# A change to a kernel

A Trainium2 kernel in Tile. Each change is traced through the code before it is run; then its result is given, and at the end why.

## The inputs

From the reference program:

~~~python
D_MODEL = 1024
BATCH = 1
SEQ = 512
DEPTH = 2
GRID_W = 64
CTX_LEN = 256
N_MOD = 9
D_FF = 2816
CONV_DIM = 512
CONV_WIDTH = 31
GDN_HEADS = 4
GDN_DK = 128
GDN_DV = 128
GDN_DIM = GDN_HEADS * GDN_DV
SHORT_CONV = 5
GDN_CHUNK = 64
EVEN_IN = 2 * CONV_DIM + 4 * GDN_DIM + 4 * GDN_HEADS
EVEN_MIX = CONV_DIM + GDN_DIM
S5_DIM = 512
S5_GROUP_CH = 16
S5_GROUPS = S5_DIM // S5_GROUP_CH
S5_STATE = 64
EPS = 1e-6
kernel_name = 'hybrid_conv_deltanet_s5_prefix_trunk'
_first_inputs = setup_inputs
_narrow_inputs = setup_inputs
~~~

The reference program's inputs, by name, type and shape:

~~~text
x: float32 [1, 512, 1024]
c: float32 [1, 1024]
ctx: float32 [1, 256, 1024]
c_ctx: float32 [1024]
w_mod: float32 [2, 1024, 9216]
b_mod: float32 [2, 9216]
norm_g: float32 [2, 3, 1024]
ffn_w13: float32 [2, 2, 1024, 5632]
ffn_w2: float32 [2, 2, 2816, 1024]
final_g: float32 [1024]
e_w_in: float32 [1, 1024, 3088]
e_conv_w: float32 [1, 31, 512]
e_conv_b: float32 [1, 512]
e_cln_g: float32 [1, 512]
e_cln_b: float32 [1, 512]
e_sconv_w: float32 [1, 5, 1536]
e_a_log: float32 [1, 2, 4]
e_dt_bias: float32 [1, 2, 4]
e_onorm_g: float32 [1, 128]
e_w_out: float32 [1, 1024, 1024]
o_w_in: float32 [1, 1024, 512]
o_lam_re: float32 [1, 2, 32, 64]
o_lam_im: float32 [1, 2, 32, 64]
o_log_step: float32 [1, 2, 32]
o_b_re: float32 [1, 2, 32, 64, 16]
o_b_im: float32 [1, 2, 32, 64, 16]
o_c_re: float32 [1, 2, 32, 16, 64]
o_c_im: float32 [1, 2, 32, 16, 64]
o_d: float32 [1, 512]
o_w_out: float32 [1, 512, 2048]
~~~

## The kernel

This version passes the check below. Parts that the changes do not touch are left out, as marked.

~~~python
from contextlib import ExitStack
import concourse.bass as bass
import concourse.tile as tile
from concourse import mybir
from concourse.masks import make_identity
from concourse._compat import with_exitstack
F32 = mybir.dt.float32
F32R = mybir.dt.float32r
I32 = mybir.dt.int32
BF16 = mybir.dt.bfloat16
AF = mybir.ActivationFunctionType
ALU = mybir.AluOpType
P = 128
D = 1024
KD = 8
NX = 512
NCTX = 256
NT = NX + NCTX
FF = 2816
NFC = 22
EPS = 1e-6
# ... lines 22 to 28 stand in the diff
    tc: tile.TileContext,
    x, c, ctxt, c_ctx, w_mod, b_mod, norm_g, ffn_w13, ffn_w2, final_g,
    e_w_in, e_conv_w, e_conv_b, e_cln_g, e_cln_b, e_sconv_w, e_a_log, e_dt_bias, e_onorm_g, e_w_out,
    o_w_in, o_lam_re, o_lam_im, o_log_step, o_b_re, o_b_im, o_c_re, o_c_im, o_d, o_w_out,
    k_mask, k_perm, k_eye,
    out,
):
    nc = tc.nc
    ctx.enter_context(tc.manual_schedule())
    V, SC, GP = nc.vector, nc.scalar, nc.gpsimd
    pools = {}
    def open_pool(key, side="left", bufs=1, name=None):
        pools[key] = tc.tile_pool(name=name or key, bufs=bufs, side=side)
        return pools[key].__enter__()
    def close_pool(key):
        pools.pop(key).__exit__(None, None, None)
    const = ctx.enter_context(tc.tile_pool(name="const", bufs=1))
    wraw = ctx.enter_context(tc.tile_pool(name="wraw", bufs=NRAW))
    wspl = ctx.enter_context(tc.tile_pool(name="wspl", bufs=2))
    psum = ctx.enter_context(tc.tile_pool(name="psum", bufs=7, space=bass.MemoryType.PSUM))
    psum_mod = ctx.enter_context(tc.tile_pool(name="psm", bufs=1, space=bass.MemoryType.PSUM))
    def PS(name):
        return psum.tile([P, 512], F32, tag="ps", name=name)
    ident = const.tile([P, P], F32, name="ident")
    make_identity(nc, ident)
    ones = const.tile([P, P], F32, name="ones")
    nc.vector.memset(ones, 1.0)
    hT = const.tile([P, KD, NT], F32, name="hT")
    XS, CS = slice(0, NX), slice(NX, NT)
    mm = nc.tensor.matmul
# ... lines 59 to 61 left out
    class Job:
        def __init__(self, load, view, shape, split=True):
            self.load, self.view, self.shape, self.split, self.late = load, view, shape, split, False
            load.uses += 1
    def step(fn, *jobs):
        return (fn, list(jobs))
    def run_steps(steps):
        jobs = [j for _, js in steps for j in js]
        loads = [j.load for j in jobs]
# ... lines 71 to 74 left out
                ld.raw = wraw.tile([P, 2048], F32, tag="raw", name=f"raw{st['nl']}")
# ... lines 76 to 80 left out
        def advance(must):
            while st["nj"] < len(jobs):
                j = jobs[st["nj"]]
                if st["nj"] >= must and (j.load.raw is None or (j.split and (st["out"] >= 2 or (j.late and T["hold"])))):
                    return
                st["nj"] += 1
                src = j.view(j.load.raw)
                if not j.split:
# ... lines 89 to 91 left out
                hi = wspl.tile([P] + list(j.shape), F32R, tag="whi", name=f"wh{st['nj']}")
                lo = wspl.tile([P] + list(j.shape), F32R, tag="wlo", name=f"wl{st['nj']}")
                SC.activation(hi, src, AF.Copy)
                V.tensor_tensor(lo, src, hi.bitcast(F32), ALU.subtract)
                j.out = (hi, lo)
# ... lines 97 to 103 left out
        for fn, js in steps:
            used += len(js)
            st["held"] = sum(j.split for j in js)
# ... lines 107 to 109 left out
            for j in js:
                if not j.split:
# ... lines 112 to 133 left out
    def with_bg(steps, gen, n):
        def wrap(fn):
            def f(*w):
                fn(*w)
                for _ in range(n):
                    next(gen, None)
            return f
        return [(wrap(fn) if any(j.split for j in js) else fn, js) for fn, js in steps]
    NP1 = 121
    par = const.tile([P, NP1], F32, name="par")
# ... lines 144 to 148 left out
    eps_c = const.tile([P, 1], F32, name="eps_c")
    V.memset(eps_c, EPS)
    NORM_O, CONVB_O, CLNG_O, CLNB_O, ONORM_O, SCONV_O = 0, 48, 52, 56, 60, 61
    mrow_p = ctx.enter_context(tc.tile_pool(name="mrow", bufs=1))
    np_ = ctx.enter_context(tc.tile_pool(name="norm", bufs=1))
    tmp = ctx.enter_context(tc.tile_pool(name="tmp", bufs=2))
    acc = np_.tile([P, NT + 8], F32, name="acc")
    rst = np_.tile([P, NT + 8], F32, name="rst")
# ... lines 157 to 170 stand in the diff
        SC.activation(dst, src_ps, AF.Abs_reciprocal_sqrt, bias=eps_c, scale=scale)
        V.tensor_scalar(m, src_ps, scale, EPS, ALU.mult, ALU.add)
        V.tensor_tensor(u, dst, dst, ALU.mult)
        V.scalar_tensor_tensor(u, u, -0.5, m, ALU.mult, ALU.mult)
        V.scalar_tensor_tensor(dst, u, 1.5, dst, ALU.add, ALU.mult)
    def stat_pe(z):
        s, _ = STR[z]
        ps = PS("rms")
        mm(ps[:, :s.stop - s.start], ones, acc[:, s], start=True, stop=True)
        return ps
    def stat_fin(z, ps):
        s, _ = STR[z]
        n = s.stop - s.start
        rsqrt_newton(rst[:, s], ps[:, :n], 1.0 / D, n)
    def normalise(l, i, z):
        s, v = STR[z]
        n = s.stop - s.start
        hi, lo = T["xn" + z]
        for k in range(KD):
            t = tmp.tile([P, NX], F32, tag="sq", name=f"nt{k}")[:, :n]
            V.scalar_tensor_tensor(t, hT[:, k, s], gsc[l][:, i, v, k:k + 1], rst[:, s], ALU.mult, ALU.mult)
            sh = modc[l][:, v, 3 * i * 8 + k:3 * i * 8 + k + 1]
            SC.activation(hi[:, k], t, AF.Identity, bias=sh)
# ... lines 194 to 201 stand in the diff
        p = open_pool("gt")
        T["g"] = (p.tile([P, 4, NT], F32R, name="gh"), p.tile([P, 4, NT], F32R, name="gl"))
    def split(hi, lo, src):
        SC.activation(hi, src, AF.Copy)
        V.tensor_tensor(lo, src, hi.bitcast(F32), ALU.subtract)
    def mmk(targets, w, first, last):
        wh, wl = w
        for ps, xh, xl in targets:
            mm(ps, wh, xh, start=first, stop=False)
        for ps, xh, xl in targets:
            mm(ps, wh, xl, start=False, stop=False)
        for ps, xh, xl in targets:
            mm(ps, wl, xh, start=False, stop=last)
    def xk(z, k):
        hi, lo = T["xn" + z]
        return hi[:, k], lo[:, k]
    def banks(names, zs):
        r = {}
        if "x" in zs:
            r["x"] = [PS(n + "x") for n in names]
        if "c" in zs:
            r["c"] = []
            for i, n in enumerate(names):
                if i % 2 == 0:
                    b = PS(n + "c")
# ... lines 227 to 235 left out
    def project_first(ws, z, kouter, M=P):
        r = []
        if kouter:
            for g in range(0, len(ws), 2):
                bk = [PS(f"pf{g}{i}") for i in range(2)]
                n = NX if z == "x" else NCTX
# ... lines 242 to 254 left out
    def mod_steps(l, g):
        nb = 4 if g < 4 else 2
        res = {}
        def mk(k):
            def emit(raw):
                nc.sync.dma_start(raw[:, :nb * 512], w_mod[l, k * P:(k + 1) * P, g * 2048:g * 2048 + nb * 512])
            def fn(raw):
                if k == 0:
                    res["ps"] = psum_mod.tile([P, 512], F32, tag="pmod", name=f"mod{l}{g}")
                for j in range(nb):
                    mm(res["ps"][32 * j:32 * j + 32], cs[:, k, :], raw[:, j * 512:(j + 1) * 512],
                       start=(k == 0), stop=(k == KD - 1))
                if k == KD - 1:
                    res["rt"] = rt = mrow_p.tile([P, 512], F32, tag="rt", name=f"rt{l}{g}")
                    SC.copy(rt[:32 * nb], res["ps"][:32 * nb])
            return step(fn, Job(Load(emit), lambda raw: raw, None, split=False))
        def finish():
            pt = psum_mod.tile([P, 512], F32, tag="pmod", name=f"modt{l}{g}")
            for q in range(4):
                mm(pt[:, q * 8:q * 8 + 2 * nb].rearrange("p (j v) -> p j v", v=2), res["rt"][:32 * nb, q * P:(q + 1) * P],
# ... lines 275 to 279 left out
            for i, n in enumerate((1, 4, 7)):
                if g * 16 <= n * 8 < g * 16 + 16:
                    for v in range(2):
                        V.scalar_tensor_tensor(
                            gsc[l][:, i, v], modc[l][:, v, n * 8:n * 8 + 8], 1.0,
                            par[:, NORM_O + (l * 3 + i) * 8:NORM_O + (l * 3 + i) * 8 + 8], ALU.add, ALU.mult)
# ... lines 286 to 288 left out
        return [mk(k) for k in range(KD)] + [step(finish)]
    def ffn_steps(l, fi, zs, zt, nxt, parts=PARTS):
# ... lines 291 to 294 left out
        def evac(z, gslot, a, b):
            s, _ = STR[z]
            n = s.stop - s.start
            gh, gl = T["g"]
            sa = tmp.tile([P, SAW], F32, tag="sa", name="sa")[:, :n]
            SC.activation(sa, a, AF.Silu)
            V.tensor_tensor(sa, b, sa, ALU.mult)
            SC.activation(gh[:, gslot, s], sa, AF.Copy)
            V.tensor_tensor(gl[:, gslot, s], sa, gh[:, gslot, s].bitcast(F32), ALU.subtract)
# ... lines 304 to 318 left out
        def resid(m, z, ps, lastpart):
            s, v = STR[z]
            V.scalar_tensor_tensor(hT[:, m, s], ps, ml[:, v, gate * 8 + m:gate * 8 + m + 1], hT[:, m, s], ALU.mult, ALU.add)
            if lastpart:
                sq_acc(m, s)
        def gk(z, k):
            s, _ = STR[z]
# ... lines 326 to 395 left out
    dram = ctx.enter_context(tc.tile_pool(name="dram", bufs=1, space=bass.MemoryType.DRAM))
    HW = 918
    CW = 888
    NPOOL = 10
    NPOOL2 = 16
    hD = dram.tile([2, P, HW], F32, name="hD")
    cD = dram.tile([4, P, CW], F32, name="cD")
# ... lines 403 to 407 left out
    nD = dram.tile([4, P, NT], F32, name="nD")
# ... lines 409 to 413 left out
    ORDER = [[4, 5, 0, 1, 2, 3], [5, 4, 3, 2, 1, 0]]
    def open_mixer():
# ... lines 416 to 429 left out
        T["hb"] = [p.tile([P, HW], F32, name=f"hb{i}") for i in range(2)]
        T["ca"] = p.tile([P, CW], F32, name="ca")
        T["cp"] = p.tile([P, CW], F32, name="cp")
# ... lines 433 to 436 left out
    def conv31(m, hb, ca, cp, ct):
        w = lambda j: cwT[:, j * 4 + m:j * 4 + m + 1]
        n = NPOOL if ct is not None else NPOOL2
        pj = list(range(31 - n, 31))
        GP.tensor_scalar(cp, hb[:, pj[0]:pj[0] + CW], w(pj[0]), par[:, CONVB_O + m:CONVB_O + m + 1], ALU.mult, ALU.add)
        V.tensor_scalar(ca, hb[:, 0:CW], w(0), None, ALU.mult)
        yield
        k = 1
        for j in range(1, 31 - n):
            V.scalar_tensor_tensor(ca, hb[:, j:j + CW], w(j), ca, ALU.mult, ALU.add)
            while k < n and k * (31 - n) < j * n:
                if ct is not None:
                    t = ct
                    GP.tensor_scalar(t, hb[:, pj[k]:pj[k] + CW], w(pj[k]), None, ALU.mult)
                else:
                    t = tmp.tile([P, SAW], F32, tag="sa", name="ctt")
                    SC.activation(t, hb[:, pj[k]:pj[k] + CW], AF.Copy, scale=w(pj[k]))
                GP.tensor_tensor(cp, cp, t, ALU.add)
                k += 1
            yield
        while k < n:
            t = tmp.tile([P, SAW], F32, tag="sa", name="ctt")
            SC.activation(t, hb[:, pj[k]:pj[k] + CW], AF.Copy, scale=w(pj[k]))
            GP.tensor_tensor(cp, cp, t, ALU.add)
            k += 1
            yield
        V.tensor_tensor(ca, ca, cp, ALU.add)
        nc.sync.dma_start(cD[m], ca)
        yield
# ... lines 466 to 472 left out
    def even_steps():
        W_in = e_w_in[0]
        def glu_evac(m, a, b):
            if m > 1:
                conv_taps(1000, m - 2)
            hb = T["hb"][m % 2]
            for z in ("x", "c"):
                s, _ = STR[z]
                n = s.stop - s.start
                sa = tmp.tile([P, SAW], F32, tag="sa", name="gl")[:, :n]
# ... lines 483 to 489 left out
            if m < 2:
                T["convq"].append((m, conv31(m, hb, T["ca"], T["cp"], T["ct"])))
            else:
                nc.sync.dma_start(hD[m - 2], hb)
# ... lines 494 to 500 left out
        def glu(m):
            def fn(w):
                bk = project([(lambda a: lambda k: (w[0][:, a, k], w[1][:, a, k]))(a) for a in range(2)], ("x", "c"))
                held_back()
                glu_evac(m, {z: bk[z][0] for z in "xc"}, {z: bk[z][1] for z in "xc"})
            return step(fn, pair_job(W_in, m * P, 512 + m * P, P, KD))
        def qkv(q):
            def fn(w):
                bk = project([(lambda i: lambda k: (w[0][:, k, hs(i)], w[1][:, k, hs(i)]))(i) for i in range(2)], ("x", "c"))
                held_back()
                for i in range(2):
                    t = 2 * q + i
                    cr = tmp.tile([P, SAW], F32, tag="sa", name=f"cr{t}")
                    for o in (0, 514, 772):
                        V.memset(cr[:, o:o + 2], 0.0)
                    SC.copy(cr[:, 2:514], bk["x"][i])
                    SC.copy(cr[:, 516:772], bk["c"][i])
                    cv = acc if t % 2 == 0 else rst
                    wc = lambda j: par[:, SCONV_O + j * 12 + t:SCONV_O + j * 12 + t + 1]
                    V.tensor_scalar(cv[:, 0:770], cr[:, 0:770], wc(0), None, ALU.mult)
                    for j in range(1, 5):
                        V.scalar_tensor_tensor(cv[:, 0:770], cr[:, j:j + 770], wc(j), cv[:, 0:770], ALU.mult, ALU.add)
                    if t < 8:
                        dst = T["qk"][:, t]
                    else:
                        dst = cv
                    SC.activation(dst[:, XS], cv[:, 0:512], AF.Silu)
                    SC.activation(dst[:, CS], cv[:, 514:770], AF.Silu)
                    if t < 8:
                        T["sqq"].append(t)
                    if t >= 8:
                        T["vq"].append((t - 8, cv))
                conv_taps(5)
            return step(fn, cols_job(W_in, 1024 + q * 256, 256, KD))
        def held_back():
            for t in T["sqq"]:
                i, h = t // 4, t % 4
                sq = tmp.tile([P, SAW], F32, tag="sa", name=f"sq{t}")
                SC.activation(sq[:, :NT], T["qk"][:, t], AF.Square)
                pn = PS("sqn")
                for cp in range(6):
                    mm(pn[:, cp:cp + 1], sq[:, cp * P:(cp + 1) * P], ones[:, 0:1], start=True, stop=True)
                V.tensor_scalar(T["nrm"][:, i * 24 + h:i * 24 + 24:4], pn[:, :6], EPS, None, ALU.add)
            T["sqq"].clear()
            for h, cv in T["vq"]:
                to_tokens(cv, [(vD, (lambda h: lambda cp: T["cst"][:, RINV, cp * 8 + h:cp * 8 + h + 1])(h))], h)
            T["vq"].clear()
        def to_tokens(src, outs, col):
            for a, n in ((0, 4), (4, 2)):
                pt = PS("tt")
                for j in range(n):
                    nc.tensor.transpose(pt[:, hs(j)], src[:, (a + j) * P:(a + j + 1) * P], ident)
                for dst, scale in outs:
                    ts = tmp.tile([P, 512], F32, tag="rs_m", name="ts")
                    for j in range(n):
                        SC.activation(ts[:, hs(j)], pt[:, hs(j)], AF.Copy, scale=scale(a + j))
                    nc.sync.dma_start(dst[a:a + n, :, col * P:(col + 1) * P].rearrange("c p f -> p c f"),
                                      ts[:, :n * P].rearrange("p (c f) -> p c f", c=n))
        def gate(q):
            def fn(w):
                bk = project([(lambda i: lambda k: (w[0][:, k, hs(i)], w[1][:, k, hs(i)]))(i) for i in range(2)], ("x", "c"))
                for i in range(2):
                    sa = tmp.tile([P, SAW], F32, tag="sa", name="sg")
                    SC.activation(sa[:, XS], bk["x"][i], AF.Silu)
                    SC.activation(sa[:, CS], bk["c"][i], AF.Silu)
                    nc.sync.dma_start(sgD[2 * q + i], sa[:, :NT])
                conv_taps(11)
            return step(fn, cols_job(W_in, 2560 + q * 256, 256, KD))
        def ab_fn(w):
            bk = project([lambda k: (w[0][:, k], w[1][:, k])], ("x", "c"), M=16)
            held_back()
            ab = tmp.tile([P, SAW], F32, tag="sa", name="abT")
            SC.copy(ab[:16, XS], bk["x"][0][:16])
            SC.copy(ab[:16, CS], bk["c"][0][:16])
            pt = PS("abt")
            for cp in range(6):
                nc.tensor.transpose(pt[:, cp * 16:cp * 16 + 16], ab[:16, cp * P:(cp + 1) * P], ident[:16, :16])
            V.tensor_copy(T["abt"], pt[:, :96].rearrange("p (c f) -> p c f", c=6))
        def exp_acc(dst, src, t):
            SC.activation(dst, src, AF.Exp)
            SC.activation(t, dst, AF.Ln)
            V.tensor_tensor(t, src, t, ALU.subtract)
            V.scalar_tensor_tensor(dst, t, 1.0, dst, ALU.add, ALU.mult)
        def scal1():
# ... lines 585 to 589 left out
            for cp in range(6):
                V.tensor_tensor(c4(z)[:, cp], ab5[:, cp, :, 0], adt[:, 8:16].rearrange("p (d h) -> p d h", d=2), ALU.add)
# ... lines 592 to 608 left out
            for cp in range(6):
                V.scalar_tensor_tensor(S(LA)[:, cp * 8:cp * 8 + 8], z[:, cp * 8:cp * 8 + 8], -1.0, ea, ALU.mult, ALU.mult)
        def scal1b():
            S = lambda i: T["cst"][:, i]
            sc, t = T["scl"], T["small"][:, 2]
            pg = PS("gcum")
            for d in range(2):
                mm(pg[:, d * 24:d * 24 + 24], T["tri"][:, d], c4(S(LA))[:, :, d], start=True, stop=True)
            mm(pg[:, 64:112], ones, S(LA), start=True, stop=True)
            for d in range(2):
                V.tensor_copy(c4(S(G))[:, :, d], pg[:, d * 24:d * 24 + 24].rearrange("p (c h) -> p c h", c=6))
            V.tensor_tensor(t, pg[:, 64:112], S(G), ALU.subtract)
# ... lines 621 to 634 left out
            V.tensor_tensor(sc[:, BRK], S(BETA), S(RK), ALU.mult)
            V.tensor_tensor(sc[:, BRK2], sc[:, BRK], S(RK), ALU.mult)
            V.tensor_tensor(sc[:, KTS], sc[:, KTS], S(RK), ALU.mult)
            V.tensor_tensor(sc[:, RQEG], S(RQ), S(EG), ALU.mult)
        def ktok(h):
            def fn():
                to_tokens(T["qk"][:, 4 + h], [(kD[d], (lambda d: lambda cp: T["scl"][:, KTS, cp * 8 + d * 4 + h:cp * 8 + d * 4 + h + 1])(d)) for d in range(2)], h)
            return step(fn)
# ... lines 643 to 649 stand in the diff
            V.tensor_tensor(w_, r_, r_, ALU.mult)
            V.scalar_tensor_tensor(w_, w_, -0.5, m_, ALU.mult, ALU.mult)
            V.scalar_tensor_tensor(r_, w_, 1.5, r_, ALU.add, ALU.mult)
    def gdn_ticks():
        conv_taps(1000)
        close_pool("mxV")
        close_pool("xnx")
        close_pool("xnc")
        p = open_pool("mxB", side="right")
# ... lines 659 to 665 left out
        wkp = open_pool("work")
# ... lines 667 to 669 left out
        cvs = [wspl.tile([P, 2048], F32, tag=t_, name="cvs") for t_ in ("whi", "wlo")]
# ... lines 671 to 673 left out
        def loads(t, d):
            cp = ORDER[d][t]
            nc.sync.dma_start(kt[d], kD[d][cp])
            nc.sync.dma_start(vs[d], vD[cp])
        for d in range(2):
            loads(0, d)
        def masks():
            for d in range(2):
                for a, n in ((0, 4), (4, 3)):
                    st_ = tmp.tile([P, 512], F32, tag="rs_m", name="lst")
# ... lines 684 to 691 left out
        def prep(t, d, hp):
            cp = ORDER[d][t]
            cols = slice(cp * P, (cp + 1) * P)
            col = lambda a, h: a[:, cp * 8 + d * 4 + 2 * hp + h:cp * 8 + d * 4 + 2 * hp + h + 1]
# ... lines 696 to 698 left out
            bg = PS("growbc")
            for h in range(2):
                mm(bg[:, hs(h)], col(cst[:, G], h).to_broadcast([P, P]), ident, start=True, stop=True)
            b0 = PS("gq")
            for h in range(2):
                mm(b0[:, h * 256:h * 256 + 256].rearrange("p (a f) -> p a f", a=2),
                   qk[:, 4 + 2 * hp + h, cols], qk[:, 2 * hp + h:2 * hp + h + 5:4, cols], start=True, stop=True)
            for h in range(2):
                V.scalar_tensor_tensor(DT[:, hs(h)], bg[:, hs(h)], col(cst[:, G], h), neg[:, d], ALU.subtract, ALU.min)
            SC.activation(DT, DT, AF.Exp)
            yield
            for h in range(2):
                o = h * 256
                V.scalar_tensor_tensor(N[:, hs(h)], b0[:, o + P:o + 2 * P], col(sc[:, BRK2], h), DT[:, hs(h)], ALU.mult, ALU.mult)
            for h in range(2):
                o = h * 256
                V.scalar_tensor_tensor(Pt[:, hs(h)], b0[:, o:o + P], col(cst[:, RK], h), DT[:, hs(h)], ALU.mult, ALU.mult)
            GP.tensor_tensor(H2(Ns), H2(N), bl(0), ALU.mult)
# ... lines 717 to 722 stand in the diff
            SC.copy(Vt, bt[:, :256])
            yield
        def levels(t, d, hp):
            Ns, N, VV, Vv, Vt, bl = wk(t, d, hp)
            Wm = WM[d * 2 + hp]
            for l in range(6):
                w = PS("w")
                for h in range(2):
                    mm(w[:, hs(h)], Ns[:, hs(h)], Vt[:, hs(h)], start=True, stop=True)
                SC.copy(Wm, w[:, :256])
                if l < 5:
                    GP.tensor_tensor(H2(Ns), H2(N), bl(l + 2), ALU.mult)
                yield
                b = PS("b")
                n = 512 if l < 5 else 256
                for h in range(2):
                    mm(b[:, hs(h)], Wm[:, hs(h)], Vv[:, hs(h)], start=True, stop=True)
                if l < 5:
                    for h in range(2):
                        mm(b[:, hs(2 + h)], Vv[:, hs(h)], Wm[:, hs(h)], start=True, stop=True)
                V.tensor_tensor(VV[:, :n], VV[:, :n], b[:, :n], ALU.subtract)
                yield
        def scan(t, d):
            cp = ORDER[d][t]
            cols = slice(cp * P, (cp + 1) * P)
            col = lambda a, h: a[:, cp * 8 + d * 4 + h:cp * 8 + d * 4 + h + 1]
            Vv, Pt = Vs[d][t % 2], Ps[d][t % 2]
            S = Sst[d]
            vn = tmp.tile([P, 512], F32, tag="rs_u", name="vn")
            if t > 0:
                Xt = tmp.tile([P, 512], F32, tag="rs_m", name="Xt")
                ks = PS("ks")
                for h in range(4):
                    mm(ks[:, hs(h)], qk[:, 4 + h, cols], S[:, hs(h)], start=True, stop=True)
# ... lines 757 to 759 left out
                qs = PS("qs")
                for h in range(4):
                    mm(qs[:, hs(h)], qk[:, h, cols], S[:, hs(h)], start=True, stop=True)
                tq = tmp.tile([P, 512], F32, tag="sq", name="tq")
                for h in range(4):
                    SC.activation(tq[:, hs(h)], qs[:, hs(h)], AF.Copy, scale=col(sc[:, RQEG], h))
# ... lines 766 to 768 left out
            rx = PS("rx")
            for h in range(4):
                mm(rx[:, hs(h)], Vv[:, (h // 2) * 512 + (h % 2) * P:(h // 2) * 512 + (h % 2) * P + P], Xt[:, hs(h)], start=True, stop=True)
            for h in range(4):
                SC.activation(vn[:, hs(h)], rx[:, hs(h)], AF.Copy, scale=col(sc[:, BRK], h))
            yield
            if t < 5:
                ds = PS("ds")
                for h in range(4):
                    mm(ds[:, hs(h)], kt[d][:, hs(h)], vn[:, hs(h)], start=True, stop=True)
# ... lines 779 to 785 left out
            pv = PS("pv")
            for h in range(4):
                mm(pv[:, hs(h)], Pt[:, hs(h)], vn[:, hs(h)], start=True, stop=True)
            first = cp not in seen
            seen.add(cp)
            if t > 0:
                if not first:
                    GP.tensor_tensor(tq, tq, o_acc[:, cp], ALU.add)
                for h in range(4):
                    V.scalar_tensor_tensor(o_acc[:, cp, hs(h)], pv[:, hs(h)], col(cst[:, RQ], h), tq[:, hs(h)], ALU.mult, ALU.add)
            else:
                for h in range(4):
                    V.tensor_scalar(o_acc[:, cp, hs(h)], pv[:, hs(h)], col(cst[:, RQ], h), None, ALU.mult)
            yield
            if not first:
                ss, m_, r_, w_ = (small[:, i, cp * 4:cp * 4 + 4] for i in range(4))
                for h in range(4):
                    sqo = tmp.tile([P, 512], F32, tag="sq", name="sqo")
                    SC.activation(sqo[:, :P], o_acc[:, cp, hs(h)], AF.Square, accum_out=ss[:, h:h + 1])
                V.tensor_scalar(m_, ss, 1.0 / P, EPS, ALU.mult, ALU.add)
                rsq_small(r_, m_, w_)
                V.tensor_tensor(H4(o_acc[:, cp]), H4(o_acc[:, cp]), r_.unsqueeze(2).to_broadcast([P, 4, P]), ALU.mult)
                nc.sync.dma_start(oD[cp], o_acc[:, cp])
                yield
        bg = side_work(cvs)
        def run(gens, late, after):
            n = 0
            while gens or late:
                if n == after or not gens:
                    gens, late = gens + late, []
                for g in list(gens):
                    if next(g, "end") == "end":
                        gens.remove(g)
                next(bg, None)
                n += 1
                yield
        four = [(d, hp) for d in range(2) for hp in range(2)]
        first = [prep(0, *a) for a in four]
        for g in first:
# ... lines 825 to 902 stand in the diff
            nc.sync.dma_start(v, nD[m:m + 2, :, CS].rearrange("m p f -> p m f"))
            split(hi[:, m:m + 2], lo[:, m:m + 2], v)
        for h in range(4):
            ot = tmp.tile([P, 512], F32, tag="rs_m", name="ot")
            nc.sync.dma_start(ot[:, :NCTX].rearrange("p (c f) -> p c f", c=2), oD[4:6, :, hs(h)].rearrange("c p f -> p c f"))
# ... lines 908 to 913 stand in the diff
        pt = PS("oT")
        for j in range(n // P):
            nc.tensor.transpose(pt[:, hs(j)], ot[:, hs(j)], ident)
        V.scalar_tensor_tensor(sg, pt[:, :n], par[:, ONORM_O:ONORM_O + 1], sg, ALU.mult, ALU.mult)
        split(hi[:, 4 + h], lo[:, 4 + h], sg)
# ... lines 919 to 940 stand in the diff
            def fn(w):
                bk = project([(lambda i: lambda k: (w[0][:, k, hs(i)], w[1][:, k, hs(i)]))(i) for i in range(2)], (z,))[z]
                T.pop("pend", lambda: None)()
# ... lines 944 to 950 stand in the diff
            j.late = True
            return step(fn, j)
        return [mk(q) for q in range(4)]
    QsD = dram.tile([4, P, 2048], F32, name="QsD")
    CAD = dram.tile([4, P, 2304], F32, name="CAD")
    RTD = dram.tile([4, P, 2, 768], F32, name="RTD")
    MD = dram.tile([4, 8, 16, 240], F32, name="MD")
    s5c = const.tile([P, 32], F32, name="s5c")
    def s5_build():
        tt = GP.tensor_tensor
        p = open_pool("s5b", side="right")
        slot = lambda nm: p.tile([P, 2304], F32, tag="A", name=nm)
# ... lines 963 to 984 left out
        pt = PS("s5p")
# ... lines 986 to 1021 left out
        for _ in range(7):
# ... lines 1023 to 1074 left out
        vt(ci, ci, u_, ALU.subtract)
# ... lines 1076 to 1081 left out
        GP.memset(dcol, 0.0)
# ... lines 1083 to 1086 left out
        GP.memset(bp, 0.0)
        def view(t, off, dims):
            e = t[:, off:off + 1]
            return bass.AP(tensor=e.tensor, offset=e.offset, ap=[list(e.ap[0])] + [list(x) for x in dims])
        def cmul(o, a, br, bi):
# ... lines 1092 to 1094 left out
            tt(o[0], o[0], t0, ALU.subtract)
# ... lines 1096 to 1194 left out
    def nxt_u(z, ps):
# ... lines 1196 to 1200 left out
        hi, lo = T["u"] = (p.tile([P, KD, NT], F32R, name="uh"), p.tile([P, KD, NT], F32R, name="ul"))
# ... lines 1202 to 1204 left out
                t = tmp.tile([P, NX], F32, tag="sq", name=f"nt{k}")[:, :s.stop - s.start]
# ... lines 1206 to 1210 left out
    def uproj_step():
# ... lines 1212 to 1216 left out
        def fn(*ws):
# ... lines 1218 to 1234 left out
            for s in (6, 7):
                ps = PS(f"u{s}")[:96]
# ... lines 1237 to 1240 left out
    def s5_ticks():
# ... lines 1242 to 1247 left out
        def block(b):
# ... lines 1249 to 1261 left out
            rho = tmp.tile([P, SAW], F32, tag="sa", name="rho")[:, :768].rearrange("p (c n) -> p c n", c=8)
# ... lines 1263 to 1270 left out
            t_ = tmp.tile([P, SAW], F32, tag="sa", name="t_")[:, :768].rearrange("p (c n) -> p c n", c=8)
# ... lines 1272 to 1295 left out
            a0 = tmp.tile([P, 512], F32, tag="sq", name="a0").rearrange("p (c n) -> p c n", c=8)
# ... lines 1297 to 1310 left out
            for q in range(4):
                for g2 in range(2):
                    mm(pys[g2][:64, q * 128:q * 128 + 128], U[0][:, 2 * q + g2, 32:96], km[:, 2 * q + g2], start=True, stop=False)
                for d, t0 in ((0, 1), (1, 0)):
                    cl = d * 4 + q
                    for i in range(2):
                        for g2 in range(2):
                            rows = slice(g2 * 64, g2 * 64 + 64)
                            mm(pys[g2][:64, q * 128:q * 128 + 128], X[i][rows, cl],
# ... lines 1320 to 1325 left out
            pz = PS("pz")
            for s in range(8):
                nc.tensor.transpose(pz[:, s * 64:s * 64 + 64], zt_[:, s], ident[:64, :64])
            SC.activation(zh[:, b], pz, AF.Copy)
            V.tensor_tensor(zl[:, b], pz, zh[:, b].bitcast(F32), ALU.subtract)
            yield
        gens = []
        nb = 0
        n = 0
        while gens or nb < 4:
            if nb < 4 and n % 4 == 0:
                gens.append(block(nb))
                nb += 1
            for g in list(gens):
                if next(g, "end") == "end":
                    gens.remove(g)
            n += 1
            yield
        close_pool("s5D")
        close_pool("s5C")
        close_pool("s5A")
    def glu_steps(after):
        W = o_w_out[0]
        def mk(j):
            def fn(w):
                zh, zl = T["z"]
                for i in range(2):
                    m = 2 * j + i
                    pa, pg = PS(f"sa{m}"), PS(f"sg{m}")
                    for a, ps in ((1, pg), (0, pa)):
                        for k in range(4):
                            mmk([(ps, zh[:, k], zl[:, k])], (w[0][:, a, k, hs(i)], w[1][:, a, k, hs(i)]), k == 0, k == 3)
                    t = tmp.tile([P, SAW], F32, tag="sa", name=f"sgl{m}")
                    SC.activation(t[:, XS], pg, AF.Sigmoid)
                    V.tensor_tensor(t[:, XS], pa, t[:, XS], ALU.mult)
                    hv = hT[:, m, XS].rearrange("p (n s) -> p s n", s=8)
                    V.scalar_tensor_tensor(hv, t[:, XS].rearrange("p (s n) -> p s n", s=8), modc[1][:, 0, 40 + m:41 + m], hv, ALU.mult, ALU.add)
                    sq_acc(m, XS)
                if j == 3:
                    after()
            return step(fn, pair_job(W, j * 256, D + j * 256, 256, 4))
        return [mk(j) for j in range(4)]
    def final():
        fp = open_pool("fin", bufs=2)
        fg = fp.tile([P, D], F32, name="fg", bufs=1)
        SC.dma_start(fg, bass.AP(tensor=final_g.tensor, offset=final_g.offset, ap=[[0, P], [1, D]]))
        for t in range(4):
            xt = fp.tile([P, D], F32, tag="xt", name=f"xt{t}")
            ss = fp.tile([P, 8], F32, tag="ss", name=f"ss{t}")
            for h in range(2):
                pt = PS(f"fo{t}{h}")
# ... lines 1377 to 1380 left out
            SC.activation(sqt, xt, AF.Square, accum_out=ss[:, 0:1])
            rsqrt_newton(ss[:, 1:2], ss[:, 0:1], 1.0 / D, 1)
            V.scalar_tensor_tensor(sqt, xt, ss[:, 1:2], fg, ALU.mult, ALU.mult)
            nc.sync.dma_start(out[0, t * P:(t + 1) * P, :], sqt)
        close_pool("fin")
    def head():
        hd = open_pool("hd")
# ... lines 1388 to 1396 left out
        GP.dma_start(prow[0:48], norm_g.rearrange("l i (k p) -> (l i k) p", p=P))
        GP.dma_start(prow[48:52], e_conv_b[0].rearrange("(k p) -> k p", p=P))
        GP.dma_start(prow[52:56], e_cln_g[0].rearrange("(k p) -> k p", p=P))
        GP.dma_start(prow[56:60], e_cln_b[0].rearrange("(k p) -> k p", p=P))
        GP.dma_start(prow[60:61], e_onorm_g)
        GP.dma_start(prow[61:121], e_sconv_w[0].rearrange("t (k p) -> (t k) p", p=P))
        bmr = hd.tile([72, 2, P], F32, name="bmr")
        GP.dma_start(bmr, b_mod.rearrange("l (r f) -> r l f", f=P))
        cwr = hd.tile([124, P], F32, name="cwr")
        GP.dma_start(cwr, e_conv_w[0].rearrange("t (k p) -> (t k) p", p=P))
        pc = PS("pc")
        nc.tensor.transpose(pc[:, 0:16], crow, ident[:16, :16])
        V.memset(cs, 0.0)
        for v in range(2):
            SC.activation(cs[:, :, v], pc[:, 8 * v:8 * v + 8], AF.Silu)
        pp = PS("pp")
        nc.tensor.transpose(pp[:, 0:NP1], prow, ident[:NP1, :NP1])
        nc.tensor.transpose(pp[:, 256:256 + 124], cwr, ident[:124, :124])
        V.tensor_copy(par, pp[:, 0:NP1])
        V.tensor_copy(cwT, pp[:, 256:256 + 124])
        pb = PS("pb")
# ... lines 1418 to 1420 left out
    def head_x():
        xin = T["xin"]
        for t in range(6):
            for h in range(2):
                pt = PS(f"pt{t}{h}")
# ... lines 1426 to 1428 left out
        for z in ("x", "c"):
            for m in range(KD):
                sq_acc(m, STR[z][0])
            stat_fin(z, stat_pe(z))
        close_pool("hd")
        open_xn("c")
        open_xn("x")
        open_g()
    def nxt_norm(l, i):
        def f(z, ps):
            stat_fin(z, ps)
            normalise(l, i, z)
        return f
    def call(f, *a):
        return step(lambda: f(*a))
# ... lines 1444 to 1453 left out
    def program():
        S = []
        m0 = mod_steps(0, 0)
        S += [call(head)] + m0[:-1] + [call(head_x), m0[-1]]
# ... lines 1458 to 1460 left out
        S += [call(norm00)]
        zs = ("x", "c")
        f0, m1 = ffn_steps(0, 0, zs, zs, nxt_norm(0, 1), [4, 2, 4, 4, 4, 4]), mod_steps(0, 1)
        S += [f0[0]] + m1[:4] + [f0[1]] + m1[4:8] + [f0[2], m1[8]]
        S += interleave(f0[3:], m_steps(0, range(2, 4)), 1, 0.8)
        S += [call(close_pool, "gt")]
        if STOP == 1:
# ... lines 1468 to 1478 stand in the diff
        build = s5_build()
        f1 = ffn_steps(0, 1, ("c", "x"), zs, nxt_norm(1, 0))
        f2 = ffn_steps(1, 0, zs, zs, nxt_norm(1, 1) if STOP == 4 else nxt_u)
        S += with_bg(interleave(f1, m_steps(1, range(2, 5)), 4, 0.6), build, 2)
        if STOP == 3:
            return S + [step(lambda: T.pop("pend")())] + [call(close_pool, "gt"), call(close_pool, "xnx"), call(close_pool, "xnc")]
        S += with_bg(f2, build, 2)
        S += [step(lambda: [None for _ in build] and None)]
        if STOP == 4:
            S += [call(close_pool, "gt")]
        if STOP == 4:
            return S + [step(lambda: T.pop("pend")())] + [call(close_pool, "xnx"), call(close_pool, "xnc")]
        S += [uproj_step()]
        h = s5_ticks()
        S += [step(lambda: next(h, None)) for _ in range(30)] + [step(lambda: [None for _ in h] and None)]
        S += glu_steps(proj_after("x", nxt_norm(1, 2)))
        S += [call(close_pool, "s5z"), call(open_xn, "x"), call(open_g)]
        if STOP == 5:
            return S + [step(lambda: T.pop("pend")()), call(close_pool, "gt"), call(close_pool, "xnx")]
        S += [step(lambda: T.pop("pend")())]
        S += ffn_steps(1, 1, ("x",), ("x",), lambda z, ps: None)
        S += [step(lambda: T.pop("pend")()), call(close_pool, "gt"), call(close_pool, "xnx")]
# ... lines 1501 to 1529 left out
def kernel(**inputs):
# ... lines 1531 to 1533 left out
    from concourse import mybir as _mybir
    from concourse.bass_utils import run_bass_kernel_spmd as _run
# ... lines 1536 to 1551 left out
~~~

## The check

Each version is built for the chip and then run in the instruction-level simulator with its race detector on. The run must end, and the outputs must be finite and agree with the reference within bounds. A version can fail by a data race, a semaphore race, a deadlock, NaN or inf, wrong values, a read of memory that it has not written, or a refusal by the build. The simulator fills memory that was never written with NaN and refuses most reads of bytes that still belong to an earlier tile. Tile gives a tile its slot at its first write; tiles of one tag take their slots in the order in which the code first writes them, while other ready work may be reordered; a deadlock over slots is found when the kernel is built.

## Change 1, to the kernel above

~~~diff
--- before.py
+++ after.py
@@ -22,7 +22,8 @@
 STOP = 99
 NRAW = 3
 PARTS = [2, 4, 4, 4, 4, 4]
-NTICK = 150
+NTICK = 80
+NLAST = 8
 @with_exitstack
 def trunk_kernel(
     ctx: ExitStack,
@@ -157,14 +158,14 @@
     SAW = 888
     STR = {"x": (XS, 0), "c": (CS, 1)}
     T = {"hold": True}
-    def sq_acc(m, s, pool=False):
+    def sq_acc(m, s, tag="sq"):
         n = s.stop - s.start
         if m == 0:
             SC.activation(acc[:, s], hT[:, 0, s], AF.Square)
             return
-        sq = tmp.tile([P, NX], F32, tag="sq", name=f"sq{m}")
+        sq = tmp.tile([P, SAW if tag == "sa" else NX], F32, tag=tag, name=f"sq{m}")
         SC.activation(sq[:, :n], hT[:, m, s], AF.Square)
-        (GP if pool else V).tensor_tensor(acc[:, s], acc[:, s], sq[:, :n], ALU.add)
+        V.tensor_tensor(acc[:, s], acc[:, s], sq[:, :n], ALU.add)
     def rsqrt_newton(dst, src_ps, scale, n):
         m = tmp.tile([P, NX], F32, tag="rs_m", name="rs_m")[:, :n]
         u = tmp.tile([P, NX], F32, tag="rs_u", name="rs_u")[:, :n]
@@ -194,8 +195,8 @@
             V.scalar_tensor_tensor(lo[:, k], t, sh, hi[:, k].bitcast(F32), ALU.add, ALU.subtract)
             if k in (0, 3):
                 T["adv"]()
-    def open_xn(z):
-        p = open_pool("xn" + z)
+    def open_xn(z, side="left"):
+        p = open_pool("xn" + z, side=side)
         n = NX if z == "x" else NCTX
         T["xn" + z] = (p.tile([P, KD, n], F32R, name="xnh" + z), p.tile([P, KD, n], F32R, name="xnl" + z))
     def open_g():
@@ -643,7 +644,7 @@
         return ([step(first, pair_job(W_in, 0, 512, P, KD), pair_job(W_in, P, 512 + P, P, KD))]
                 + [qkv(q) for q in range(4)]
                 + [step(ab_fn, cols_job(W_in, 3072, 16, KD)), step(scal1), gate(0), step(scal1b), step(scal2), gate(1),
-                   ktok(0), ktok(1), qkv(4), ktok(2), ktok(3), qkv(5), glu(2), glu(3)])
+                   ktok(0), qkv(4), ktok(1), qkv(5), ktok(2), glu(2), ktok(3), glu(3)])
     def rsq_small(r_, m_, w_):
         SC.activation(r_, m_, AF.Abs_reciprocal_sqrt)
         for _ in range(2):
@@ -717,6 +718,8 @@
             GP.tensor_tensor(H2(Vv), ident.unsqueeze(1).to_broadcast([P, 2, P]), H2(Ns), ALU.subtract)
             GP.tensor_tensor(H2(Ns), H2(N), bl(1), ALU.mult)
             yield
+            yield
+            yield
             bt = PS("vt")
             for h in range(2):
                 nc.tensor.transpose(bt[:, hs(h)], Vv[:, hs(h)], ident)
@@ -825,78 +828,18 @@
             next(g)
         masks()
         yield from run(first, [], 0)
-        for t in range(-1, 6):
-            gens = [scan(t, d) for d in range(2)] if t >= 0 else []
-            if t < 5:
-                gens += [levels(t + 1, *a) for a in four]
-            else:
-                close_pool("work")
-                T["hold"] = False
-                merge_ctx()
+        for t in range(-1, 5):
+            gens = ([scan(t, d) for d in range(2)] if t >= 0 else []) + [levels(t + 1, *a) for a in four]
             yield from run(gens, [prep(t + 2, *a) for a in four] if t < 4 else [], 7 if t >= 0 else 1)
+        T["hold"] = False
+        T["last"] = lambda: run([scan(5, d) for d in range(2)], [], 0)
         for _ in bg:
             yield
-    def side_work(cvs):
-        def load(m):
-            t = tmp.tile([P, SAW], F32, tag="sa", name="lnc")
-            b = bass.AP(tensor=cD.tensor, offset=cD[m].offset, ap=[[CW, P], [79, 8], [1, 64]])
-            nc.sync.dma_start(t[:, XS].rearrange("p (r w) -> p r w", w=64), b)
-            nc.sync.dma_start(t[:, CS], cD[m, :, 632:888])
-            return t
-        hb, ca, cp = cvs[0][:, :HW], cvs[0][:, 1024:1024 + CW], cvs[1][:, :CW]
-        nc.sync.dma_start(hb, hD[0])
-        yield
-        yield
-        for m in (2, 3):
-            yield from conv31(m, hb, ca, cp, None)
-            if m == 2:
-                nc.sync.dma_start(hb, hD[1])
-                yield
-                yield
-        for m in range(4):
-            t = load(m)
-            yield
-            if m == 0:
-                GP.tensor_copy(acc[:, :NT], t[:, :NT])
-            else:
-                V.tensor_tensor(acc[:, :NT], acc[:, :NT], t[:, :NT], ALU.add)
-            yield
-        for z in ("x", "c"):
-            s, _ = STR[z]
-            ps = PS("lnm")[:, :s.stop - s.start]
-            mm(ps, ones, acc[:, s], start=True, stop=True)
-            SC.activation(rst[:, s], ps, AF.Copy, scale=1.0 / 512)
-            yield
-        for m in range(4):
-            t = load(m)
-            yield
-            V.tensor_tensor(t[:, :NT], t[:, :NT], rst[:, :NT], ALU.subtract)
-            nc.sync.dma_start(nD[m], t[:, :NT])
-            yield
-            if m == 0:
-                SC.activation(acc[:, :NT], t[:, :NT], AF.Square)
-            else:
-                SC.activation(t[:, :NT], t[:, :NT], AF.Square)
-                V.tensor_tensor(acc[:, :NT], acc[:, :NT], t[:, :NT], ALU.add)
-            yield
-        for z in ("x", "c"):
-            s, _ = STR[z]
-            n = s.stop - s.start
-            ps = PS("lnv")
-            mm(ps[:, :n], ones, acc[:, s], start=True, stop=True)
-            rsqrt_newton(rst[:, s], ps[:, :n], 1.0 / 512, n)
-            yield
-        for m in range(4):
-            t = tmp.tile([P, SAW], F32, tag="sa", name="lnn")
-            nc.sync.dma_start(t[:, :NT], nD[m])
-            yield
-            V.tensor_tensor(t[:, :NT], t[:, :NT], rst[:, :NT], ALU.mult)
-            SC.activation(t[:, :NT], t[:, :NT], AF.Silu, bias=par[:, CLNB_O + m:CLNB_O + m + 1], scale=par[:, CLNG_O + m:CLNG_O + m + 1])
-            nc.sync.dma_start(nD[m], t[:, :NT])
-            yield
     def merge_ctx():
+        close_pool("work")
         open_xn("c")
         hi, lo = T["xnc"]
+        T["cv"] = open_pool("hx0").tile([P, 4, 512], F32, name="hcv")
         for m in range(0, 4, 2):
             t = tmp.tile([P, SAW], F32, tag="sa", name="mc")
             v = t[:, :512].rearrange("p (m f) -> p m f", m=2)
@@ -908,6 +851,7 @@
             sg = tmp.tile([P, 512], F32, tag="rs_u", name="sgt")
             nc.sync.dma_start(sg[:, :NCTX], sgD[h, :, CS])
             head_out("c", h, ot, sg[:, :NCTX])
+        nc.sync.dma_start(T["cv"], nD[:, :, XS].rearrange("m p f -> p m f"))
     def head_out(z, h, ot, sg):
         hi, lo = T["xn" + z]
         n = sg.shape[-1]
@@ -919,22 +863,80 @@
     def merge_x():
         close_pool("mxB")
         close_pool("mxA")
-        open_xn("x")
+        open_xn("x", "right")
         p = open_pool("hx")
-        cv, sg, ot = (p.tile([P, 4, 512], F32, name=n) for n in ("hcv", "hsg", "hot"))
-        nc.sync.dma_start(cv, nD[:, :, XS].rearrange("m p f -> p m f"))
+        sg, ot = (p.tile([P, 4, 512], F32, name=n) for n in ("hsg", "hot"))
         nc.sync.dma_start(sg, sgD[:, :, XS].rearrange("m p f -> p m f"))
         for h in range(4):
             nc.sync.dma_start(ot[:, h].rearrange("p (c f) -> p c f", c=4), oD[0:4, :, hs(h)].rearrange("c p f -> p c f"))
         hi, lo = T["xnx"]
         for m in range(4):
-            split(hi[:, m], lo[:, m], cv[:, m])
+            split(hi[:, m], lo[:, m], T["cv"][:, m])
         T["hx"] = (ot, sg)
     def merge_heads():
         ot, sg = T["hx"]
         for h in range(4):
             head_out("x", h, ot[:, h], sg[:, h])
         close_pool("hx")
+        close_pool("hx0")
+    def side_work(cvs):
+        def load(m):
+            t = tmp.tile([P, SAW], F32, tag="sa", name="lnc")
+            b = bass.AP(tensor=cD.tensor, offset=cD[m].offset, ap=[[CW, P], [79, 8], [1, 64]])
+            nc.sync.dma_start(t[:, XS].rearrange("p (r w) -> p r w", w=64), b)
+            nc.sync.dma_start(t[:, CS], cD[m, :, 632:888])
+            return t
+        hb, ca, cp = cvs[0][:, :HW], cvs[0][:, 1024:1024 + CW], cvs[1][:, :CW]
+        nc.sync.dma_start(hb, hD[0])
+        yield
+        yield
+        for m in (2, 3):
+            yield from conv31(m, hb, ca, cp, None)
+            if m == 2:
+                nc.sync.dma_start(hb, hD[1])
+                yield
+                yield
+        for m in range(4):
+            t = load(m)
+            yield
+            if m == 0:
+                GP.tensor_copy(acc[:, :NT], t[:, :NT])
+            else:
+                V.tensor_tensor(acc[:, :NT], acc[:, :NT], t[:, :NT], ALU.add)
+            yield
+        for z in ("x", "c"):
+            s, _ = STR[z]
+            ps = PS("lnm")[:, :s.stop - s.start]
+            mm(ps, ones, acc[:, s], start=True, stop=True)
+            SC.activation(rst[:, s], ps, AF.Copy, scale=1.0 / 512)
+            yield
+        for m in range(4):
+            t = load(m)
+            yield
+            V.tensor_tensor(t[:, :NT], t[:, :NT], rst[:, :NT], ALU.subtract)
+            nc.sync.dma_start(nD[m], t[:, :NT])
+            yield
+            if m == 0:
+                SC.activation(acc[:, :NT], t[:, :NT], AF.Square)
+            else:
+                SC.activation(t[:, :NT], t[:, :NT], AF.Square)
+                V.tensor_tensor(acc[:, :NT], acc[:, :NT], t[:, :NT], ALU.add)
+            yield
+        for z in ("x", "c"):
+            s, _ = STR[z]
+            n = s.stop - s.start
+            ps = PS("lnv")
+            mm(ps[:, :n], ones, acc[:, s], start=True, stop=True)
+            rsqrt_newton(rst[:, s], ps[:, :n], 1.0 / 512, n)
+            yield
+        for m in range(4):
+            t = tmp.tile([P, SAW], F32, tag="sa", name="lnn")
+            nc.sync.dma_start(t[:, :NT], nD[m])
+            yield
+            V.tensor_tensor(t[:, :NT], t[:, :NT], rst[:, :NT], ALU.mult)
+            SC.activation(t[:, :NT], t[:, :NT], AF.Silu, bias=par[:, CLNB_O + m:CLNB_O + m + 1], scale=par[:, CLNG_O + m:CLNG_O + m + 1])
+            nc.sync.dma_start(nD[m], t[:, :NT])
+            yield
     def out_proj(l, w_dram, z, after):
         s, v = STR[z]
         def mk(q):
@@ -944,7 +946,7 @@
                 for i in range(2):
                     m = 2 * q + i
                     V.scalar_tensor_tensor(hT[:, m, s], bk[i], modc[l][:, v, 40 + m:41 + m], hT[:, m, s], ALU.mult, ALU.add)
-                    sq_acc(m, s)
+                    sq_acc(m, s, "sa")
                 if q == 3:
                     after()
             j = cols_job(w_dram, q * 256, 256, KD)
@@ -1468,11 +1470,13 @@
             return S + [step(lambda: T.pop("pend")())] + [call(close_pool, "xnx"), call(close_pool, "xnc")]
         S += even_steps()
         g = gdn_ticks()
-        ticks = [step(lambda: next(g, None)) for _ in range(NTICK)] + [step(lambda: [None for _ in g] and None)]
+        ticks = [step(lambda: next(g, None)) for _ in range(NTICK)] + [step(lambda: print("left", len([None for _ in g])) and None)]
         S += interleave(ticks, m_steps(0, range(4, 5)) + m_steps(1, range(0, 2)), 6, 3)
         oc = out_proj(0, e_w_out[0], "c", proj_after("c", nxt_norm(0, 2)))
         ox = out_proj(0, e_w_out[0], "x", proj_after("x", nxt_norm(0, 2)))
-        S += [call(merge_x)] + oc[:2] + [call(merge_heads)] + oc[2:] + ox
+        lt = [step(lambda: next(T["run"], None)) for _ in range(NLAST)]
+        S += [call(merge_ctx), call(lambda: T.update(run=T["last"]()))]
+        S += lt[:2] + oc[:1] + lt[2:4] + oc[1:2] + lt[4:] + [call(merge_x)] + oc[2:3] + [call(merge_heads)] + oc[3:] + ox
         if STOP == 2:
             return S + [step(lambda: T.pop("pend")())] + [call(close_pool, "xnx"), call(close_pool, "xnc")]
         S += [call(open_g)]
~~~

### Trace

1. Hunks in order.
 - `NTICK` goes from 150 to 80 and `NLAST = 8` is new.
 - `sq_acc` loses `pool` and gains `tag`, so it can take a `"sa"` slot of width 888.
 - `open_xn` gains a side.
 - `ktok` and `qkv` steps are reordered.
 - `prep` gains two empty yields.
 - `gdn_ticks` stops at t=4, sets `T["last"]` and drains `bg`.
 - `side_work` moves with its printed body unchanged.
 - `merge_ctx` closes `work`, opens `hx0` (4×512 F32 = 8 KiB) and loads `T["cv"]`.
 - `merge_x` puts `xnx` on the right side and drops `cv` from `hx`.
 - `out_proj` uses tag `"sa"`.
 - `program` places eight `lt` ticks among `oc` steps.

2. `sq_acc`: with `tag="sa"` the tile is [P, 888] and `sq[:, :n]` has n ≤ 512. The square is on ScalarE and the add on VectorE, both SBUF fp32. No printed call passes `pool=`, so the removed argument is missed by no visible caller.

3. Reordered steps: `qkv(4)` computes t=8 into `acc` and t=9 into `rst`, and queues both in `vq`. Could `ktok(1)` or `qkv(5)` lose them? `ktok` works on `T["qk"]`, `T["scl"]` and an `rs_m` tile and touches neither `acc` nor `rst`. `qkv(5)` calls `held_back()` after its projection and before its own writes to `cv`, so both are transposed first. t=10 and 11 are then consumed by `held_back()` in `glu(2)`. Both `ktok` inputs come from `scal1b`, `scal2` and earlier `qkv` steps. Every `kD` write still precedes `gdn_ticks`.

4. Empty yields in `prep`: for t >= 0 late preps join at tick 7. The segment that writes `N`, `Pt` and `Ns` stays at tick 8. The `Vt` copy moves from tick 9 to tick 11. `levels` reads its own `Vt` last at tick 10 (l=5), but for t+1 and so in the other of the two buffers `Vs[d][t % 2]`, so there is no conflict before or after the move. No PSUM tile spans the new yields, since `b0` is last read before them and `PS("vt")` is requested after them. `run` still ends only when every generator is exhausted, so levels(t+2) start after that copy.

5. What does the deferred scan need? At t=5, d=0 gives cp=3 and d=1 gives cp=0. It reads `Vs[d][1]`, `Ps[d][1]`, `S`, `vs[d]`, `qk`, `cst`, `sc`, `o_acc` and `small`. Are any in `work`, which `merge_ctx` now closes first? The former code also executed `close_pool("work")` before advancing the t=5 scans, so those bytes were already read with that pool closed. The mxA and mxB closures remain in `merge_x`, after `lt[4:]`. That dependence is settled.

6. Does `merge_ctx` read finished context? It reads `oD[4:6]`. Chunk 4 is met at t=0 (d=0) and t=1 (d=1), and chunk 5 at t=1 (d=0) and t=0 (d=1). Both are stored at t=1. `nD` is complete because `for _ in bg: yield` precedes the end of `g`, and the catch-all tick drains `g` before `merge_ctx`. The new `T["cv"]` load therefore follows all four final `nD[m]` stores in code, and Tile generates the DRAM waits. The print expression returns None, and `None and None` is None, as before.

7. Are eight ticks enough? The visible yields of scan(5) are one after `vn`, one after the `o_acc` update and one after `oD[cp]`. The ranges 757–759, 766–768 and 779–785 are left out. One yield in each of the first two makes five, since the third lies under `if t < 5:`, which t=5 skips. The generator needs a fifth `next` to issue the store and a sixth to end. `run` advances both directions each tick, so eight covers it. `after=0` meets an empty `late` and does no harm. `next(bg, None)` on the exhausted generator is harmless too. At t=5 both chunks were seen at t=2, so `first` is false, the normalisation runs, and `oD[3]` and `oD[0]` are stored before `merge_x`.

8. Slots while scans are suspended: after `lt[:2]` the two scans hold `Xt` in both `rs_m` slots and `tq` in both `sq` slots; `vn` takes both `rs_u` slots only when it is written in the next tick. An interleaved `oc` step asking for `sq` would wait on a tile whose last reader comes later in code, hence a deadlock question. `oc[0]` and `oc[1]` call `sq_acc(m, s, "sa")`, so they take `sa` slots, which no scan holds. Could `T.pop("pend", ...)` run a normalise there, using `rs_m`? `proj_after("c")` fires only at q==3, in `oc[3]`, after the scans. An older pend would have been consumed before the mixer; that code is left out. `merge_ctx` itself uses `rs_m` and `rs_u` before `lt[0]` creates the scan tiles. For PSUM, each projection adds two `c` halves against seven banks, with the scan tiles mostly consumed in their own segment.

9. `wspl` slots: `cvs` occupies one slot of `whi` and one of `wlo`. Is `hold` released too early? `side_work` needs `cvs` only through its two `conv31` runs, about 38 background ticks. The six runs of up to 12 ticks or more pass that well before t=4 ends. `T["hold"] = False` therefore comes after the last `cvs` access, and late splits can take that slot. Reducing `NTICK` only moves the remainder into one step and leaves generator order unchanged.

10. `acc` is written by `sq_acc` in `oc[0]` and `oc[1]` while the scans continue. `side_work` has ended and the scan does not use `acc`. `oc` reads all of `xnc`: slots 0–3 by `split`, 4–7 by `head_out`, all in `merge_ctx`. `merge_x` fills `xnx[0:4]` from `T["cv"]`, and `merge_heads` fills the rest before `ox`.

11. Pool order. Left: `work` closes, then `xnc`, `hx0` and `hx` open, and `hx` then `hx0` close. Right: `mxB` and `mxA` close, then `xnx` opens. Later `s5b` opens on the right above `xnx`. Could `xnx` be closed beneath it? The build generator is drained by `[None for _ in build]` before `uproj_step()`. The place where `nxt_u` closes `xnx` (1196–1200) and the end of `s5_build` are left out. The STOP==4 branch keeps `gt`, `xnx` and `xnc` open past that drain, which is consistent with closure afterwards. The left close of `gt` then `xnc` remains nested.

12. Space at `merge_ctx`: `xnc` is 16 KiB and `hx0` 8 KiB, 24 KiB in place of `work`. The size of `work` is left out, so the total cannot be formed. It serves the working matrices of four (d, hp) pairs. Preps for t+2 write `Ns` at tick 8 while levels still read theirs at tick 10, which implies more than one set of at least that tile. In `merge_x` the live sum is 16+8+16+32 KiB, the same 72 KiB as before.

13. Weighing: no visible access lacks its writer or order. The riskiest new access is the `sq` tile of an `oc` step between suspended scans, closed by `sq_acc(m, s, "sa")`. The residual doubts are the right-side nesting of `xnx` under `s5b` and the space for `hx0`, both build refusals if real. The forecast is a pass.

Verdict before the run: it passes the check (chance of passing: 77 in 100).

### Result

The version passed the check.

## Why change 1 passed

A near version deadlocked:

~~~text
DeadlockException: Deadlock detected!
Tile raw107_9682 (needed by I-9683, InstDMACopy from kernel.py::117) is waiting for a slot of tag 'raw' of pool 'wraw' (bufs=3); all of that tag's slots are held by raw104_9498, raw105_9504, raw106_9512.
Tile sq1_9675 (needed by I-9676, InstActivation from kernel.py::167) is waiting for a slot of tag 'sq' of pool 'tmp' (bufs=2); all of that tag's slots are held by tq_9608, tq_9618.
If the tiles on a line above must be live at the same time, raise bufs= for their tag or give some of them another tag.
  line 1552, in kernel: with _tile.TileContext(nc) as tc:
~~~

From that version to this one:

~~~diff
--- before.py
+++ after.py
@@ -159,12 +159,12 @@
     STR = {"x": (XS, 0), "c": (CS, 1)}
     T = {"hold": True}
-    def sq_acc(m, s, pool=False):
+    def sq_acc(m, s, tag="sq"):
         n = s.stop - s.start
         if m == 0:
             SC.activation(acc[:, s], hT[:, 0, s], AF.Square)
             return
-        sq = tmp.tile([P, NX], F32, tag="sq", name=f"sq{m}")
+        sq = tmp.tile([P, SAW if tag == "sa" else NX], F32, tag=tag, name=f"sq{m}")
         SC.activation(sq[:, :n], hT[:, m, s], AF.Square)
-        (GP if pool else V).tensor_tensor(acc[:, s], acc[:, s], sq[:, :n], ALU.add)
+        V.tensor_tensor(acc[:, s], acc[:, s], sq[:, :n], ALU.add)
     def rsqrt_newton(dst, src_ps, scale, n):
         m = tmp.tile([P, NX], F32, tag="rs_m", name="rs_m")[:, :n]
@@ -947,5 +947,5 @@
                     m = 2 * q + i
                     V.scalar_tensor_tensor(hT[:, m, s], bk[i], modc[l][:, v, 40 + m:41 + m], hT[:, m, s], ALU.mult, ALU.add)
-                    sq_acc(m, s)
+                    sq_acc(m, s, "sa")
                 if q == 3:
                     after()
~~~

The weakest place is `S += lt[:2] + oc[:1] + lt[2:4] + oc[1:2] + lt[4:]`, which issues projection steps while both final scans are suspended.

Each `scan(5, d)` creates `tq` under tag `"sq"` of pool `tmp`, whose `bufs=2`. Its last use is the later `V.scalar_tensor_tensor(o_acc[:, cp, hs(h)], ...)`. In the near version `sq_acc(m, s)` also asked for `"sq"`. At `m == 0` it returns without a temporary, so the first request is `sq1_9675`. The message shows both slots held by `tq_9608` and `tq_9618`. Their releasing reads come in later `lt` steps, behind the blocked square, so the wait closes on itself. The stalled `raw107_9682` load is likely a knock-on: its three slots belong to loads whose use also lies beyond the stall.

Here `sq_acc(m, s, "sa")` takes another tag. No printed scan line requests `"sa"`, and the background generator is drained before `merge_ctx`, so the square can be written and released between scan ticks.

The deciding rule, from the message, the stated slot rule and the kernel's `tc.manual_schedule()`: once all slots of its tag are held, a tile cannot take one until a holder is released, and a release that depends on the blocked request, or stands behind it in an engine's fixed order as here, cannot rescue it. The build refuses that cycle, so the near version gave no program. A chip run of the passing version is not run.

The trace in hindsight. The forecast was right. Step 8 decided it: it found both `"sq"` slots held by `tq` across an interleaved `oc` step and closed the risk with the `"sa"` tag, exactly the near version's fault. The recounts hold: 38 background ticks for the two `conv31` runs, the `Vt` copy moving from tick 9 to tick 11, and 72 KiB live in `merge_x` before and after.

The pass settles the doubts of steps 11 and 12: the nesting of `xnx` and the space for `hx0` were accepted. Step 7 assumed one yield in each of the first two left-out ranges, step 12 inferred the contents of `work`, and step 5 did not see where `Vs` and `Ps` live. Steps 8 and 11 also leaned on unseen `pend` and `xnx` handling.

To carry over. When steps are interleaved with suspended generators, list every tile the generators hold across a yield and compare its tag and `bufs` with each tile the inserted steps request. Under `tc.manual_schedule()`, a helper called inside those steps needs a tag whose slots are not all held by tiles whose release stands behind that helper's request.
